# A change to a kernel

A Trainium2 kernel in Tile for eight cores. Each change is traced through the code before it is run; then its result is given, and at the end why.

## The inputs

From the reference program:

~~~python
D_MODEL = 1024
BATCH = 1
SEQ = 1024
DEPTH = 1
ATTN_HEADS = 8
HEAD_DIM = 64
ATTN_WIDTH = ATTN_HEADS * HEAD_DIM
Q_BLOCK = 128
POOL_WINDOWS = (2, 4, 8, 16)
POOL_GROUPS = len(POOL_WINDOWS)
POOL_WIDTH = D_MODEL - ATTN_WIDTH
POOL_GROUP_DIM = POOL_WIDTH // POOL_GROUPS
IN_WIDTH = 3 * ATTN_WIDTH + ATTN_HEADS + POOL_WIDTH
N_EXPERT_GROUPS = 4
EXPERTS_PER_GROUP = 8
TOP_K_EXPERT = 2
D_EXPERT = 256
N_MOD = 6
EPS = 1e-6
NEG_INF = -1e30
FGATE_BIAS_INIT = 3.0
kernel_name = "hybrid_fox_pool_hmoe_adaln"
_drawn_inputs = setup_float32
def setup_float32(seed: int = 0) -> dict:
    key = jax.random.key(0)
    ks = jax.random.split(key, 20)
    f32 = jnp.float32
    D, L = D_MODEL, DEPTH
    G, E, F = N_EXPERT_GROUPS, EXPERTS_PER_GROUP, D_EXPERT
    def nrm(k, shape, scale):
        return jax.random.normal(k, shape, f32) * scale
    return {
        "x": nrm(ks[0], (BATCH, SEQ, D), 1.0),
        "c": nrm(ks[1], (BATCH, D), 1.0),
        "norm_mix_g": 1.0 + nrm(ks[2], (L, D), 0.02),
        "norm_ffn_g": 1.0 + nrm(ks[3], (L, D), 0.02),
        "norm_final_g": 1.0 + nrm(ks[4], (D,), 0.02),
        "w_ada": nrm(ks[5], (L, D, N_MOD * D), 0.5 * D ** -0.5),
        "b_ada": nrm(ks[6], (L, N_MOD * D), 0.02),
        "w_in": nrm(ks[7], (L, D, IN_WIDTH), D ** -0.5),
        "b_fgate": FGATE_BIAS_INIT + nrm(ks[8], (L, ATTN_HEADS), 0.1),
        "w_pool": nrm(ks[9], (L, POOL_GROUPS, POOL_GROUP_DIM, POOL_GROUP_DIM), POOL_GROUP_DIM ** -0.5),
        "pool_scale": 1.0 + nrm(ks[10], (L, POOL_WIDTH), 0.1),
        "w_out": nrm(ks[11], (L, D, D), D ** -0.5),
        "w_router_group": nrm(ks[12], (L, D, G), D ** -0.5),
        "b_router_group": nrm(ks[13], (L, G), 0.01),
        "w_router_expert": nrm(ks[14], (L, G, D, E), D ** -0.5),
        "b_router_expert": nrm(ks[15], (L, G, E), 0.01),
        "w_expert_gate": nrm(ks[16], (L, G, E, D, F), D ** -0.5),
        "w_expert_up": nrm(ks[17], (L, G, E, D, F), D ** -0.5),
        "w_expert_down": nrm(ks[18], (L, G, E, F, D), F ** -0.5),
    }
def setup_float32(seed=0):
    import zlib
    import numpy as np
    out = dict(_drawn_inputs(seed))
    spreads = {}
    factors = {'norm_mix_g': 8.0,
     'norm_ffn_g': 5.44,
     'norm_final_g': 2.876,
     'b_fgate': 7.891,
     'b_router_group': 8.0,
     'b_router_expert': 8.0}
    for name, (base, spread) in spreads.items():
        noise = np.random.default_rng([zlib.crc32(name.encode()), seed]).standard_normal(out[name].shape)
        drawn = base * np.exp(spread * noise) if base else spread * noise
        out[name] = __import__('jax').numpy.asarray(drawn.astype(out[name].dtype))
    for name, factor in factors.items():
        out[name] = (out[name] * factor).astype(out[name].dtype)
    return out
def setup_inputs():
    return {k: jnp.asarray(v).astype(jnp.bfloat16) for k, v in setup_float32(0).items()}
~~~

## The kernel

This version passes the check below. Parts that the changes do not touch are left out, as marked.

~~~python
import contextlib
import numpy as np
import concourse.bass as bass
import concourse.tile as tile
from concourse import mybir
f32 = mybir.dt.float32
bf16 = mybir.dt.bfloat16
f16 = mybir.dt.float16
AF = mybir.ActivationFunctionType
ALU = mybir.AluOpType
AX = mybir.AxisListType
RG = [list(range(8))]
ALLAX = ("core_a", "core_b", "hbm")
EPS = 1e-6
BIG = 1e30
C = 24
LIM = C
H = C // 2
# ... lines 19 to 25 left out
def kernel(tc, ins, outs):
    nc = tc.nc
    PE, DV, AC, PL, SP = nc.tensor, nc.vector, nc.scalar, nc.gpsimd, nc.sync
# ... lines 29 to 33 left out
    def exchange(dst, src, pat, rearr):
        with tc.collective(replica_groups=RG, shared_outs=[dst], sems=1) as cc:
            (recv,) = cc.sems
            kw = {"rearrange": pat} if rearr else {"repeat": pat}
            inc = cc.remote_dma_broadcast_einops(dst, src, remote_sem=recv, **kw)
            cc.wait_inc(recv, inc, acquire=[dst])
    with contextlib.ExitStack() as es:
        cp = es.enter_context(tc.sbuf_pool(name="const", bufs=1))
        wk = es.enter_context(tc.sbuf_pool(name="work", bufs=2))
        pp = es.enter_context(tc.psum_pool(name="ps", bufs=2))
        es.enter_context(tc.manual_schedule())
        def psw(nm):
            return pp.tile([128, 1024], f32, name=nm, tag="w", bufs=2)
        def psn(nm):
            return pp.tile([128, 512], f32, name=nm, tag="n", bufs=2)
        def psa(nm):
            return pp.tile([128, 512], f32, name=nm, tag="acc", bufs=2)
# ... lines 51 to 55 left out
        AC.dma_start(out=stg[0:48, :], in_=ins["b_ada"][0, :].rearrange("(r f) -> r f", f=128))
# ... lines 57 to 60 left out
        AC.dma_start(out=stg[48:56, :], in_=ins["norm_mix_g"][0, :].rearrange("(r f) -> r f", f=128))
        AC.preload_act_table_set("natural_log_exp_and_others")
        AC.dma_start(out=stg[56:64, :], in_=ins["norm_ffn_g"][0, :].rearrange("(r f) -> r f", f=128))
        AC.dma_start(out=stg[64:68, :], in_=ins["pool_scale"][0, :].rearrange("(r f) -> r f", f=128))
# ... lines 65 to 76 left out
        identf = cp.tile([128, 128], f32, name="identf")
        PL.memset(identf[:], 1.0)
        PL.affine_select(out=identf[:], in_=identf[:], compare_op=ALU.is_equal, fill=0.0, base=0,
                         pattern=[[-1, 128]], channel_multiplier=1)
        ident = cp.tile([128, 128], bf16, name="ident")
        PL.tensor_copy(ident[:], identf[:])
# ... lines 83 to 88 left out
        PL.tensor_copy(ident16[:], identf[:])
# ... lines 90 to 94 left out
        onesf = cp.tile([128, 128], f32, name="onesf")
        PL.memset(onesf[:], 1.0)
        onesb = cp.tile([128, 128], bf16, name="onesb")
        PL.memset(onesb[:], 1.0)
        sg = cp.tile([128, 2], f32, name="sg")
        DV.tensor_scalar(sg[:, 0:1], ccb[:], -1.0, 80.0, ALU.mult, ALU.min)
        AC.activation(sg[:, 0:1], sg[:, 0:1], AF.Exp)
        ssq = cp.tile([128, 1], f32, name="ssq")
        jk = cp.tile([128, 1024], bf16, name="jk", tag="jk")
        AC.activation(jk[:], xo[:], AF.Square, scale=1.0 / 32, accum_out=ssq[:])
        DV.tensor_scalar_add(sg[:, 0:1], sg[:, 0:1], 1.0)
        DV.reciprocal(sg[:, 0:1], sg[:, 0:1])
        DV.tensor_tensor(sg[:, 1:2], sg[:, 0:1], ccb[:], ALU.mult)
        cact = cp.tile([128, 2], bf16, name="cact")
        DV.tensor_copy(cact[:, 0:1], sg[:, 1:2])
        DV.tensor_tensor(cact[:, 1:2], sg[:, 1:2], cact[:, 0:1], ALU.subtract)
        part = cp.tile([128, 33], f32, name="part")
        PL.tensor_scalar(ssq[:], ssq[:], EPS, None, ALU.add)
# ... lines 113 to 115 left out
        def xpose(j):
            pt = pp.tile([128, 8, 128], bf16, name=f"pt{j}", tag="n", bufs=2)
            for k in range(8):
                PE.transpose(pt[:, k], xs[:, j, 128 * k:128 * k + 128], ident[:])
            return pt
        def xevac(j, pt, eng):
            dst = xT[:, :, 16 + 128 * j:144 + 128 * j]
            if eng is DV:
                DV.tensor_copy(dst, pt[:])
            else:
                AC.activation(dst, pt[:], AF.Copy)
        pm = psa("pm")
# ... lines 128 to 131 left out
        pst = pp.tile([128, 128], bf16, name="pst", tag="acc", bufs=2)
        PE.transpose(pst[:, 0:68], stg[:], ident[0:68, 0:68])
        cols = cp.tile([128, 80], f32, name="cols")
        DV.tensor_copy(cols[:, 0:68], pst[:, 0:68])
        bada = cols[:, 0:48]
        g1, g2, psc = cols[:, 48:56], cols[:, 56:64], cols[:, 64:68]
        xevac(1, xpose(1), DV)
        after(SP.dma_start(out=xs[:, 2], in_=xv[:, 2]), part_i)
# ... lines 140 to 146 left out
        allp2 = cp.tile([128, 8, 64], f32, name="allp2", tag="allp2")
        cc2 = es.enter_context(contextlib.ExitStack())
        cx2 = cc2.enter_context(tc.collective(replica_groups=RG, shared_outs=[allp2[:]], sems=1))
# ... lines 150 to 152 left out
        mod = cp.tile([128, 48], f32, name="mod")
        sh_m, sc_m, gt_m = mod[:, 0:8], mod[:, 8:16], mod[:, 16:24]
        sh_f, sc_f, gt_f = mod[:, 24:32], mod[:, 32:40], mod[:, 40:48]
        DV.tensor_reduce(out=red[:], in_=allp[:, :, 0:32].rearrange("p r (n u) -> p n r u", u=2), op=ALU.add, axis=AX.XY)
        DV.tensor_tensor(mod[:, 0:16], red[:], bada[:, 0:16], ALU.add)
        gm = cp.tile([128, 8], f32, name="gm")
        DV.scalar_tensor_tensor(gm[:], sc_m, 1.0, g1, ALU.add, ALU.mult)
# ... lines 160 to 162 left out
        DV.tensor_tensor(r1s[:, :, 1], r1[:], r1s[:, :, 0], ALU.subtract)
        shs = cp.tile([128, 8, 2], bf16, name="shs")
        DV.tensor_copy(shs[:, :, 0], sh_m)
        DV.tensor_tensor(shs[:, :, 1], sh_m, shs[:, :, 0], ALU.subtract)
        after(SP.dma_start(out=wada[:, 2048:4096], in_=ins["w_ada"][0, :, 2048:4096]), r1_i)
# ... lines 168 to 178 left out
        SP.dma_start(out=fix[:].rearrange("p a b -> p (a b)"),
                     in_=fixd[bass.ds(pid_sp, 1), :].to_broadcast([128, 64]))
        wp = cp.tile([128, 4, 1024], bf16, name="wp", tag="wp")
        SP.dma_start(out=wp[:], in_=ins["w_out"][0, 512:1024, :].rearrange("(g p) d -> p g d", p=128))
# ... lines 183 to 185 left out
        prb = psw("prb")
        for j in range(8):
            for u in range(2):
                PE.matmul(prb[:, 128 * j:128 * j + 128], r1s[:, j, u:u + 1].to_broadcast([128, 128]), ident[:],
                          start=u == 0, stop=u == 1)
        pb = psa("pb")
# ... lines 192 to 196 left out
        for k in range(8):
            for u in range(2):
                PE.matmul(pb[:, 64:129], shs[:, k, u:u + 1].to_broadcast([128, 128]), win[:, k, 128:193],
                          start=k == 0 and u == 0, stop=False, skip_group_check=True)
        PE.matmul(pb[:, 128:129], onesb[0:1, :], bfg[:], start=False, stop=True, skip_group_check=True)
        whi = cp.tile([128, 8, 193], bf16, name="whi")
        wlo = cp.tile([128, 8, 193], bf16, name="wlo")
        for k in range(8):
            AC.activation(whi[:, k], win[:, k, 0:193], AF.Copy, scale=gm[:, k:k + 1])
            DV.scalar_tensor_tensor(wlo[:, k], win[:, k, 0:193], gm[:, k:k + 1], whi[:, k], ALU.mult, ALU.subtract)
            if k in (1, 3, 5):
                xevac(3 + k // 2, xpose(3 + k // 2), DV)
        bias = cp.tile([128, 66], f32, name="bias")
        DV.tensor_copy(bias[:, 1:66], pb[:, 64:129])
        DV.tensor_tensor(bias[:, 0:1], pb[:, 0:1], qsc[:, 0:1], ALU.mult)
        xevac(6, xpose(6), AC)
        xevac(7, xpose(7), DV)
        for h in range(2):
            AC.activation(RB[:, 512 * h:512 * h + 512], prb[:, 512 * h:512 * h + 512], AF.Copy, scale=qsc[:, 0:1])
        triu = cp.tile([128, 128], f32, name="triu")
        PL.memset(triu[:], 1.0)
        PL.affine_select(out=triu[:], in_=triu[:], compare_op=ALU.is_ge, fill=0.0, base=0,
                         pattern=[[1, 128]], channel_multiplier=-1)
        mask1 = cp.tile([128, 128], bf16, name="mask1")
        PL.memset(mask1[:], 0.0)
        PL.affine_select(out=mask1[:], in_=mask1[:], compare_op=ALU.is_ge, fill=BIG, base=0,
                         pattern=[[-1, 128]], channel_multiplier=1)
        QB = cp.tile([98, 1024], bf16, name="QB", tag="QB")
        PL.memset(QB[64:67, :], 1.0)
        xown = cp.tile([128, 8, 144], bf16, name="xown")
        RW = cp.tile([128, 144], f32, name="RW")
        xg32 = cp.tile([128, 8, 144], f32, name="xg32", tag="t1")
        xg = cp.tile([128, 2, 8, 144], bf16, name="xg", tag="xg")
        DV.tensor_copy(xown[:], xT[:, :, bass.ds(pid_dv * 128, 144)])
        DV.tensor_scalar_mul(RW[:], RBp[:, bass.ds(pid_dv * 128, 144)], qsc[:, 1:2])
        PL.tensor_tensor(xg32[:], xown[:], gm[:].unsqueeze(2).to_broadcast([128, 8, 144]), ALU.mult)
        PL.tensor_copy(xg[:, 0], xg32[:])
        PL.tensor_tensor(xg[:, 1], xg32[:], xg[:, 0], ALU.subtract)
        V = cp.tile([128, 8, 65], f32, name="V", tag="V")
        for j in range(8):
            pv = (psn if j % 2 else psa)(f"pv{j}")
# ... lines 238 to 243 left out
            DV.scalar_tensor_tensor(V[:, j], pv[:, 0:65], r1[:, j:j + 1], bias[:, 1:66], ALU.mult, ALU.add)
        z = V[:, :, 64]
        lt = cp.tile([128, 8, 2], f32, name="lt")
        DV.scalar_tensor_tensor(lt[:, :, 0], z, -1.0, z, ALU.mult, ALU.min)
        AC.activation(lt[:, :, 1], lt[:, :, 0], AF.Exp)
        AC.activation(lt[:, :, 1], lt[:, :, 1], AF.Ln, bias=1.0)
        lf = cp.tile([128, 8], f32, name="lf")
        DV.scalar_tensor_tensor(lf[:], z, 0.0, lt[:, :, 1], ALU.min, ALU.subtract)
        lfx = cp.tile([128, 8], f32, name="lfx")
        DV.memset(lfx[:, 0:1], 0.0)
        DV.tensor_tensor_scan(lfx[:, 1:8], onesf[:, 0:7], lf[:, 0:7], 0.0, ALU.mult, ALU.add)
# ... lines 255 to 264 left out
        def qk_out(pq, h):
            s = slice(512 * h, 512 * h + 512)
            T = wk.tile([128, 512], f32, name="T", tag="T")
            DV.tensor_tensor(T[:], pq[:], RB[:, s], ALU.mult)
            AC.activation(KK[64:128, s], T[64:128], AF.Identity, bias=bias[64:128, 0:1])
            DV.tensor_scalar(QQ[0:64, s], T[0:64], bias[0:64, 0:1], None, ALU.add)
            AC.activation(KK[0:64, s], T[64:128], AF.Identity, bias=bias[64:128, 0:1])
            DV.scalar_tensor_tensor(QQ[64:128, s], T[0:64], bias[0:64, 0:1], QQ[0:64, s], ALU.add, ALU.subtract)
            PL.tensor_copy(QB[0:64, s], QQ[0:64, s])
            DV.scalar_tensor_tensor(KB[0:64, s], T[64:128], bias[64:128, 0:1], KK[64:128, s], ALU.add, ALU.subtract)
        pq0 = psa("pq0")
        qk_mm(pq0, 0, range(0, 2))
        pf = psn("pf")
        PE.matmul(pf[:, 0:8], triu[:], lf[:], start=True, stop=False)
        PE.matmul(pf[:, 0:8], onesf[:], lfx[:], start=False, stop=True)
# ... lines 280 to 282 left out
        DV.tensor_tensor(fr[:], pf[:, 0:8], Fs[:, :, 0], ALU.subtract)
        DV.tensor_copy(Fs[:, :, 1], fr[:])
        DV.tensor_tensor(Fs[:, :, 2], fr[:], Fs[:, :, 1], ALU.subtract)
        qk_mm(pq0, 0, range(2, 5))
        prow = psw("prow")
        for j in range(8):
            PE.matmul(prow[0:3, 128 * j:128 * j + 128], Fs[:, j], ident[:], start=True, stop=True)
        for h in range(2):
            AC.activation(KB[64:67, 512 * h:512 * h + 512], prow[0:3, 512 * h:512 * h + 512], AF.Copy)
# ... lines 292 to 294 left out
        PL.tensor_tensor(VB[:], V[:, :, 0:64], VA[:], ALU.subtract)
        pq1 = psa("pq1")
# ... lines 297 to 300 left out
            SP.dma_start(out=wr[:, :, 4 + 8 * g:12 + 8 * g],
                         in_=ins["w_router_expert"][0, g].rearrange("(k p) e -> p k e", p=128))
        brow = cp.tile([1, 36], bf16, name="brow")
        SP.dma_start(out=brow[:, 0:4], in_=ins["b_router_group"][:, :])
        SP.dma_start(out=brow[:, 4:36], in_=ins["b_router_expert"][:].rearrange("o g e -> o (g e)"))
        gfb = cp.tile([128, 1024], bf16, name="gfb")
        SP.dma_start(out=gfb[:], in_=ins["norm_final_g"][:].partition_broadcast(128))
        wa = cp.tile([128, 8, 1024], bf16, name="wa", tag="xs")
        wav = ins["w_out"][0, 0:512, :].rearrange("(h p) d -> p h d", p=64)
        SP.dma_start(out=wa[0:64], in_=wav)
        SP.dma_start(out=wa[64:128], in_=wav)
        wgu = cp.tile([128, 4, 8, 512], bf16, name="wgu", tag="wgu")
        wd = cp.tile([128, 4, 2, 1024], bf16, name="wd", tag="wada")
        wgv = ins["w_expert_gate"].rearrange("o g e (k p) f -> p (o g e) k f", p=128)
        wuv = ins["w_expert_up"].rearrange("o g e (k p) f -> p (o g e) k f", p=128)
        wdv = ins["w_expert_down"].rearrange("o g e (k p) d -> p (o g e) k d", p=128)
        def load_gu(e):
            SP.dma_start(out=wgu[:, e, :, 0:256], in_=wgv[:, bass.ds(pid_sp * 4 + e, 1)].rearrange("p o k f -> p (o k) f"))
            SP.dma_start(out=wgu[:, e, :, 256:512], in_=wuv[:, bass.ds(pid_sp * 4 + e, 1)].rearrange("p o k f -> p (o k) f"))
        def load_wd(e):
            SP.dma_start(out=wd[:, e], in_=wdv[:, bass.ds(pid_sp * 4 + e, 1)].rearrange("p o k d -> p (o k) d"))
        for e in range(4):
            load_gu(e)
            load_wd(e)
        mx = cp.tile([128, 8, 4], f32, name="mx")
        A = cp.tile([128, 8, 128], bf16, name="A")
        P_, PT_, PO_, AH_, P1_ = {}, {}, {}, {}, {}
        def att_s(j):
            qs = slice(128 * j, 128 * j + 128)
            w = 128 * (j + 1)
            p1 = P1_[j] = psn(f"p1_{j}") if j < 3 else psw(f"p1_{j}")
            for b in range(0, w, 512):
                e = min(w, b + 512)
                PE.matmul(p1[:, b:e], QQ[:, qs], KK[:, b:e], start=True, stop=False)
# ... lines 335 to 346 stand in the diff
            for i in range(j + 1):
                PE.transpose(pt[:, i], P[:, 128 * i:128 * i + 128], ident16[:])
            PT = PT_[j] = wk.tile([128, 8, 128], f16, name="PTj", tag="PTj")
            m = (j + 2) // 2
            DV.tensor_copy(PT[:, 0:m], pt[:, 0:m])
            if j + 1 > m:
                AC.activation(PT[:, m:j + 1], pt[:, m:j + 1], AF.Copy)
        def att_v(j):
            po = psa(f"po{j}")
            PT = PT_[j]
            for i in range(j + 1):
                PE.matmul(po[:, 0:64], PT[:, i], VA[:, i], start=i == 0, stop=False)
# ... lines 359 to 365 stand in the diff
            PE.transpose(pa[:], AH_[j][:], ident[:])
            return AC.activation(A[:, j], pa[:], AF.Copy)
        U = cp.tile([128, 4, 144], f32, name="U")
        S4 = cp.tile([128, 4, 144], f32, name="S4")
        B1 = cp.tile([128, 4, 144], f32, name="B1")
        B2 = cp.tile([128, 4, 144], f32, name="B2")
        df = cp.tile([128, 4, 128], f32, name="df", tag="df")
        dh = cp.tile([128, 2, 4, 128], bf16, name="dh")
        mh = cp.tile([128, 2, 4, 128], bf16, name="mh")
        pus = []
        def pool_u(gs, mk):
            pu = mk(f"pu{gs[0]}")
            pus.append((gs, pu))
            for g in gs:
                n = 0
                for k in range(8):
                    for u in range(2):
                        PE.matmul(pu[:, 256 * (g % 2):256 * (g % 2) + 144], wu[:, k, 128 * g:128 * g + 128], xg[:, u, k],
                                  start=n == 0, stop=n == 15)
                        n += 1
        def pool_evac(i):
            gs, pu = pus[i]
            DV.tensor_tensor(U[:, gs[0]:gs[0] + 2], pu[:].rearrange("p (g x) -> p g x", g=2)[:, :, 0:144],
                             RW[:].unsqueeze(1).to_broadcast([128, 2, 144]), ALU.mult)
        def pool_sums():
            PL.tensor_tensor(B1[:, 1:4, 1:144], U[:, 1:4, 1:144], U[:, 1:4, 0:143], ALU.add)
            PL.tensor_tensor(B2[:, 2:4, 3:144], B1[:, 2:4, 3:144], B1[:, 2:4, 1:142], ALU.add)
            PL.tensor_tensor(S4[:, 0:1, 1:144], U[:, 0:1, 1:144], U[:, 0:1, 0:143], ALU.add)
            PL.tensor_tensor(S4[:, 1:2, 3:144], B1[:, 1:2, 3:144], B1[:, 1:2, 1:142], ALU.add)
            PL.tensor_tensor(B1[:, 3:4, 7:144], B2[:, 3:4, 7:144], B2[:, 3:4, 3:140], ALU.add)
            PL.tensor_tensor(S4[:, 2:3, 7:144], B2[:, 2:3, 7:144], B2[:, 2:3, 3:140], ALU.add)
            PL.tensor_tensor(S4[:, 3:4, 15:144], B1[:, 3:4, 15:144], B1[:, 3:4, 7:136], ALU.add)
            PL.tensor_tensor(S4[:, :, 16:32], S4[:, :, 16:32], fix[:], ALU.mult)
# ... lines 399 to 406 stand in the diff
                for u in range(2):
                    PE.matmul(pmx[:, 128 * g:128 * g + 128], wpool[:, g], dh[:, u, g], start=u == 0, stop=u == 1)
            mf = wk.tile([128, 512], f32, name="mf", tag="T")
# ... lines 410 to 417 stand in the diff
        ioi = cp.tile([128, 8, C], mybir.dt.int32, name="ioi")
        epsc = cp.tile([128, 1], f32, name="epsc")
# ... lines 420 to 525 stand in the diff
                    PE.matmul(mixv(d), wa[:, hh, 128 * d:128 * d + 128], AR[:, hh], start=False, stop=hh == 7,
# ... lines 527 to 542 stand in the diff
        send = cp.tile([128, 4, 8, 8, C], bf16, name="send", tag="xT")
# ... lines 544 to 554 stand in the diff
        mix_mm(3)
        post_mm(1)
# ... lines 557 to 570 stand in the diff
        DV.tensor_scalar(pen[:], lg[:, 0:4], sm[:, 0:1], -BIG, ALU.is_lt, ALU.mult)
        lem = cp.tile([128, 32], f32, name="lem")
        DV.tensor_tensor(lem[:].rearrange("p (g e) -> p g e", g=4), lg[:, 4:36].rearrange("p (g e) -> p g e", g=4),
                         pen[:].unsqueeze(2).to_broadcast([128, 4, 8]), ALU.add)
        t8 = cp.tile([128, 8], f32, name="t8")
# ... lines 576 to 592 stand in the diff
        e4 = cp.tile([128, 4], f32, name="e4")
        ex = cp.tile([128, 32], f32, name="ex")
        comb = cp.tile([128, 32], bf16, name="comb")
        combv = comb[:].rearrange("p (s e) -> p e s", e=4)
# ... lines 597 to 604 stand in the diff
                    k = k0 + kk
                    PE.matmul(pd[:, 256 * kk:256 * kk + 8 * C], h2[:, 128 * k:128 * k + 128],
# ... lines 607 to 618 stand in the diff
        def arrived(e):
            cc.wait_inc(cc.sems[e], incs[e], acquire=[rcv[:, e]])
        def weights():
# ... lines 622 to 627 stand in the diff
            DV.reciprocal(sm[:, 6:7], sm[:, 5:6])
            DV.tensor_scalar_mul(comb[:], ex[:], sm[:, 6:7])
        def combine_weights(e):
            for h in range(2):
                DV.tensor_tensor(OHW[:, e, h], OH[:, e, :, h * H:(h + 1) * H],
                                 combv[:, e].unsqueeze(2).to_broadcast([128, 8, H]), ALU.mult)
            pw = pp.tile([96, 2, 128], bf16, name=f"pw{e}", tag="n", bufs=2)
# ... lines 635 to 643 stand in the diff
            for ft in range(4):
# ... lines 645 to 677 stand in the diff
            fgu = cp.tile([128, 8, 512], bf16, name="fgu", tag="wgu")
            fwd = cp.tile([128, 2, 1024], bf16, name="fwd", tag="V")
            hT = cp.tile([128, 8, 128], bf16, name="hT", tag="KK")
            combx = cp.tile([128, 32], f32, name="combx")
            fa = cp.tile([128, 256], f32, name="fa")
            fb = cp.tile([128, 256], bf16, name="fb")
            fT = cp.tile([128, 2, 128], bf16, name="fT")
            flag = nc.values_load(over[0:1, 0:1], min_val=0, max_val=128,
                                  skip_runtime_bounds_check_because="a count of at most 128 tokens")
            with tc.If(flag > 0):
                DV.scalar_tensor_tensor(combx[:], pos[:], float(LIM), comb[:], ALU.is_gt, ALU.mult)
                pth = pp.tile([128, 8, 128], bf16, name="pth", tag="n", bufs=2)
                for k in range(8):
                    PE.transpose(pth[:, k], h2[:, 128 * k:128 * k + 128], ident[:])
                for k in range(8):
                    AC.activation(hT[:, k], pth[:, k], AF.Identity, bias=sh_f[:, k:k + 1])
                with tc.For_i(0, 32, 1) as i:
                    SP.dma_start(out=fgu[:, :, 0:256], in_=wgv[:, bass.ds(i, 1)].rearrange("p o k f -> p (o k) f"))
                    SP.dma_start(out=fgu[:, :, 256:512], in_=wuv[:, bass.ds(i, 1)].rearrange("p o k f -> p (o k) f"))
                    SP.dma_start(out=fwd[:], in_=wdv[:, bass.ds(i, 1)].rearrange("p o k d -> p (o k) d"))
                    pfg = psn("pfg")
                    for k in range(8):
                        PE.matmul(pfg[:], hT[:, k], fgu[:, k], start=k == 0, stop=k == 7)
                    AC.activation(fa[:], pfg[:, 0:256], AF.Silu)
                    DV.tensor_scalar_mul(fa[:], fa[:], combx[:, bass.ds(i, 1)])
                    DV.tensor_tensor(fb[:], fa[:], pfg[:, 256:512], ALU.mult)
                    pfT = pp.tile([128, 2, 128], bf16, name="pfT", tag="n", bufs=2)
                    for f in range(2):
                        PE.transpose(pfT[:, f], fb[:, 128 * f:128 * f + 128], ident[:])
                    DV.tensor_copy(fT[:], pfT[:])
                    for f in range(2):
                        DV.tensor_tensor(fwd[:, f], fwd[:, f], gtb[:], ALU.mult)
                    for f in range(2):
                        for hb in range(2):
                            PE.matmul(pys[hb][:], fT[:, f], fwd[:, f, 512 * hb:512 * hb + 512], start=False, stop=False,
                                      skip_group_check=True)
# ... lines 714 to 753 stand in the diff
        ccf = es.enter_context(contextlib.ExitStack())
# ... lines 755 to 769 stand in the diff
        SP.dma_start(out=out[0].rearrange("(n p) d -> p n d", p=128), in_=FO[:])
~~~

## The check

Each version is built for the chip and then run in the instruction-level simulator with its race detector on. The run must end, and the outputs must be finite and agree with the reference within bounds. A version can fail by a data race, a semaphore race, a deadlock, NaN or inf, wrong values, a read of memory that it has not written, or a refusal by the build. The simulator fills memory that was never written with NaN and refuses most reads of bytes that still belong to an earlier tile. Tile gives a tile its slot at its first write; tiles of one tag take their slots in the order in which the code first writes them, while other ready work may be reordered; a deadlock over slots is found when the kernel is built.

## Change 1, to the kernel above

~~~diff
--- before.py
+++ after.py
@@ -335,12 +335,12 @@
                 if e == w:
                     PE.matmul(p1[:, w - 128:w], ident[:], mask1[:], start=False, stop=False, skip_group_check=True)
                 PE.matmul(p1[:, b:e], QB[0:67, qs], KB[0:67, b:e], start=False, stop=True)
+        def att_m(j):
+            DV.tensor_reduce(out=mx[:, j, 1:2], in_=P1_[j][:, 0:128 * (j + 1)], op=ALU.min, axis=AX.X)
         def att_x(j):
             w = 128 * (j + 1)
-            p1 = P1_[j]
-            DV.tensor_reduce(out=mx[:, j, 1:2], in_=p1[:, 0:w], op=ALU.min, axis=AX.X)
             P = P_[j] = wk.tile([128, 1024], f16, name="P", tag="P")
-            AC.activation(P[:, 0:w], p1[:, 0:w], AF.Exp, scale=-1.0, bias=mx[:, j, 1:2], accum_out=mx[:, j, 2:3])
+            AC.activation(P[:, 0:w], P1_[j][:, 0:w], AF.Exp, scale=-1.0, bias=mx[:, j, 1:2], accum_out=mx[:, j, 2:3])
         def att_t(j):
             pt = pp.tile([128, 8, 128], f16, name=f"ptp{j}", tag="n", bufs=2)
             P = P_[j]
@@ -359,7 +359,7 @@
                 PE.matmul(po[:, 0:64], PT[:, i], VB[:, i], start=False, stop=i == j)
             DV.reciprocal(mx[:, j, 3:4], mx[:, j, 2:3])
             ah = AH_[j] = wk.tile([128, 128], bf16, name="ah")
-            AC.activation(ah[:, 0:64], po[:, 0:64], AF.Copy, scale=mx[:, j, 3:4])
+            DV.tensor_scalar_mul(ah[:, 0:64], po[:, 0:64], mx[:, j, 3:4])
             DV.scalar_tensor_tensor(ah[:, 64:128], po[:, 0:64], mx[:, j, 3:4], ah[:, 0:64], ALU.mult, ALU.subtract)
         def att_a(j):
             pa = pp.tile([128, 128], bf16, name=f"pa{j}", tag="acc", bufs=2)
@@ -399,8 +399,8 @@
         def pool_diff():
             for g, w in enumerate((2, 4, 8, 16)):
                 DV.scalar_tensor_tensor(df[:, g], S4[:, g, 16:144], 1.0 / w, U[:, g, 16:144], ALU.mult, ALU.subtract)
-            AC.activation(dh[:, 0], df[:], AF.Copy)
-            DV.tensor_tensor(dh[:, 1], df[:], dh[:, 0], ALU.subtract)
+            PL.tensor_copy(dh[:, 0], df[:])
+            PL.tensor_tensor(dh[:, 1], df[:], dh[:, 0], ALU.subtract)
         def pool_mix():
             pmx = psn("pmx")
             for g in range(4):
@@ -410,8 +410,8 @@
             DV.tensor_tensor(mf[:].rearrange("p (g t) -> p g t", g=4), pmx[:].rearrange("p (g t) -> p g t", g=4),
                              psc.unsqueeze(2).to_broadcast([128, 4, 128]), ALU.mult)
             mfv = mf[:].rearrange("p (g t) -> p g t", g=4)
-            AC.activation(mh[:, 0], mfv, AF.Copy)
-            DV.tensor_tensor(mh[:, 1], mfv, mh[:, 0], ALU.subtract)
+            PL.tensor_copy(mh[:, 0], mfv)
+            PL.tensor_tensor(mh[:, 1], mfv, mh[:, 0], ALU.subtract)
         gtc = cp.tile([128, 8], bf16, name="gtc")
         triub = cp.tile([128, 128], bf16, name="triub")
         iot = cp.tile([128, 8, C], bf16, name="iot")
@@ -420,106 +420,129 @@
         PL.memset(epsc[:], EPS)
         wrf = cp.tile([128, 8, 36], f32, name="wrf")
         browf = cp.tile([1, 36], f32, name="browf")
+        def mixv(d):
+            return pmix[d // 4][:, 512 * (d % 4 // 2) + 128 * (d % 2):512 * (d % 4 // 2) + 128 * (d % 2) + 128]
+        def mix_pool(b):
+            for d in (2 * b, 2 * b + 1):
+                for g in range(4):
+                    for u in range(2):
+                        PE.matmul(mixv(d), wp[:, g, 128 * d:128 * d + 128], mh[:, u, g],
+                                  start=d % 2 == 0 and g == 0 and u == 0, stop=False, skip_group_check=True)
+        red2 = cp.tile([128, 32], f32, name="red2")
+        gf2 = cp.tile([128, 8], f32, name="gf2")
+        wrg = cp.tile([128, 8, 36], f32, name="wrg")
+        crow = cp.tile([128, 36], f32, name="crow")
+        def mod_rest():
+            DV.tensor_reduce(out=red2[:], in_=allp2[:].rearrange("p r (n u) -> p n r u", u=2), op=ALU.add, axis=AX.XY)
+            DV.tensor_tensor(mod[:, 16:48], red2[:], bada[:, 16:48], ALU.add)
+            DV.scalar_tensor_tensor(gf2[:], sc_f, 1.0, g2, ALU.add, ALU.mult)
+            PL.tensor_tensor(wrg[:], wrf[:], gf2[:].unsqueeze(2).to_broadcast([128, 8, 36]), ALU.mult)
+            PL.tensor_copy(gtc[:], gt_f)
+        def router_offsets():
+            pcr = psa("pcr")
+            for k in range(8):
+                PE.matmul(pcr[:, 0:36], sh_f[:, k:k + 1].to_broadcast([128, 128]), wrf[:, k], start=k == 0, stop=False)
+            PE.matmul(pcr[:, 0:36], onesf[0:1, :], browf[:], start=False, stop=True)
+            DV.tensor_copy(crow[:], pcr[:, 0:36])
         att_s(3)
+        att_m(3)
+        att_x(3)
         qk_mm(pq1, 1, range(5, 8))
-        att_x(3)
         qk_out(pq1, 1)
         pm2 = psa("pm2")
         for i in range(32):
             PE.matmul(pm2[:, 2 * i:2 * i + 2], wada[:, 2048 + 128 * i:2176 + 128 * i], cact[:], start=True, stop=True)
         DV.tensor_copy(part2[:], pm2[:, 0:64])
         inc2 = cx2.remote_dma_broadcast_einops(allp2[:], part2[:], remote_sem=cx2.sems[0], repeat="R p f -> S p R f")
-        att_s(2)
-        att_t(3)
-        att_x(2)
-        pool_u((0, 1), psa)
-        att_s(7)
-        att_x(7)
-        att_s(6)
-        pool_evac(0)
-        att_x(6)
-        att_v(3)
-        pool_u((2, 3), psn)
-        att_t(2)
-        pool_evac(1)
-        pool_sums()
-        att_t(7)
-        att_s(5)
-        att_x(5)
-        att_v(2)
-        att_a(3)
-        att_v(7)
-        att_t(6)
-        att_s(4)
-        att_x(4)
-        att_a(2)
-        att_v(6)
-        att_a(7)
-        att_t(5)
-        att_s(1)
-        att_x(1)
         PL.tensor_copy(wrf[:], wr[:])
         PL.tensor_copy(browf[:], brow[:])
         PL.tensor_copy(triub[:], triu[:])
         PL.iota(ioi[:], pattern=[[0, 8], [1, C]], base=1, channel_multiplier=0)
         PL.tensor_copy(iot[:], ioi[:])
+        att_s(2)
+        att_m(2)
+        att_t(3)
+        att_x(2)
+        pool_u((0, 1), psa)
+        att_s(7)
+        att_m(7)
+        att_t(2)
+        att_v(3)
+        att_x(7)
+        pool_evac(0)
+        att_s(6)
+        att_m(6)
+        pool_u((2, 3), psa)
+        att_t(7)
+        att_x(6)
+        pool_evac(1)
+        pool_sums()
+        att_v(2)
+        att_a(3)
+        att_s(5)
+        att_m(5)
+        att_t(6)
+        att_x(5)
+        att_v(7)
+        att_a(2)
+        att_s(4)
+        att_m(4)
+        att_t(5)
+        att_x(4)
+        att_v(6)
+        att_a(7)
+        pool_diff()
+        att_s(1)
+        att_m(1)
+        att_t(4)
+        att_x(1)
+        att_v(5)
+        att_a(6)
+        pool_mix()
+        att_s(0)
+        att_m(0)
+        att_t(1)
+        att_x(0)
         cx2.wait_inc(cx2.sems[0], inc2, acquire=[allp2[:]])
         cc2.close()
         AR = cp.tile([128, 8, 128], bf16, name="AR")
         cc3 = es.enter_context(contextlib.ExitStack())
         cx3 = cc3.enter_context(tc.collective(replica_groups=RG, shared_outs=[AR[:]], sems=1))
-        att_v(5)
-        att_a(6)
-        att_t(4)
-        att_s(0)
-        att_x(0)
-        pool_diff()
         att_v(4)
         att_a(5)
-        att_t(1)
+        att_t(0)
+        pmix = [psw("pmix0"), psw("pmix1")]
+        mix_pool(0)
         att_v(1)
-        pool_mix()
         att_a(4)
-        att_t(0)
+        mix_pool(1)
         att_v(0)
         att_a(1)
+        mix_pool(2)
         att_a(0)
+        mod_rest()
         inc3 = cx3.remote_dma_broadcast_einops(AR[:], A[:], remote_sem=cx3.sems[0], rearrange="R p S f -> S p R f")
         cx3.wait_inc(cx3.sems[0], inc3, acquire=[AR[:]])
         cc3.close()
-        pmix = [psw("pmix0"), psw("pmix1")]
-        def mixv(d):
-            return pmix[d // 2][:, 128 * (d % 2):128 * (d % 2) + 128]
-        def mix_pool(b):
-            for d in (2 * b, 2 * b + 1):
-                for g in range(4):
-                    for u in range(2):
-                        PE.matmul(mixv(d), wp[:, g, 128 * d:128 * d + 128], mh[:, u, g],
-                                  start=d % 2 == 0 and g == 0 and u == 0, stop=False, skip_group_check=True)
-        mix_pool(0)
-        mix_pool(1)
-        red2 = cp.tile([128, 32], f32, name="red2")
-        DV.tensor_reduce(out=red2[:], in_=allp2[:].rearrange("p r (n u) -> p n r u", u=2), op=ALU.add, axis=AX.XY)
-        DV.tensor_tensor(mod[:, 16:48], red2[:], bada[:, 16:48], ALU.add)
-        gf2 = cp.tile([128, 8], f32, name="gf2")
-        DV.scalar_tensor_tensor(gf2[:], sc_f, 1.0, g2, ALU.add, ALU.mult)
-        wrg = cp.tile([128, 8, 36], f32, name="wrg")
-        DV.tensor_tensor(wrg[:], wrf[:], gf2[:].unsqueeze(2).to_broadcast([128, 8, 36]), ALU.mult)
-        DV.tensor_copy(gtc[:], gt_f)
+        mix_pool(3)
+        router_offsets()
+        gtb = cp.tile([128, 1024], bf16, name="gtb", tag="jk")
+        for h in range(2):
+            pgt = psn(f"pgt{h}")
+            for k in range(4):
+                PE.matmul(pgt[:, 128 * k:128 * k + 128], gtc[:, 4 * h + k:4 * h + k + 1].to_broadcast([128, 128]), ident[:],
+                          start=True, stop=True)
+            AC.activation(gtb[:, 512 * h:512 * h + 512], pgt[:], AF.Copy)
+        def scale_wd(e):
+            for f in range(2):
+                DV.tensor_tensor(wd[:, e, f], wd[:, e, f], gtb[:], ALU.mult)
+        scale_wd(0)
         x2 = cp.tile([128, 8, 128], f32, name="x2")
-        pmix += [psn("pmix2"), psn("pmix3")]
-        mix_pool(2)
-        mix_pool(3)
-        pcr = psa("pcr")
-        for k in range(8):
-            PE.matmul(pcr[:, 0:36], sh_f[:, k:k + 1].to_broadcast([128, 128]), wrf[:, k], start=k == 0, stop=False)
-        PE.matmul(pcr[:, 0:36], onesf[0:1, :], browf[:], start=False, stop=True)
-        crow = cp.tile([128, 36], f32, name="crow")
-        DV.tensor_copy(crow[:], pcr[:, 0:36])
         sq2 = cp.tile([128, 8, 128], bf16, name="sq2", tag="xg")
         x2g = cp.tile([128, 8, 128], bf16, name="x2g", tag="KK")
-        pr2 = psa("pr2")
-        plg = psa("plg")
+        prl = psn("prl")
+        pr2, plg = prl[:, 0:1], prl[:, 64:100]
+        px = pp.tile([128, 1024], bf16, name="px", tag="n", bufs=2)
         def mix_mm(b):
             for d in (2 * b, 2 * b + 1):
                 for hh in range(8):
@@ -527,16 +550,18 @@
                               skip_group_check=True)
         def mix_post(b):
             for d in (2 * b, 2 * b + 1):
-                i = DV.scalar_tensor_tensor(x2[:, d], mixv(d), gt_m[:, d:d + 1], xown[:, d, 16:144], ALU.mult, ALU.add)
+                DV.scalar_tensor_tensor(x2[:, d], mixv(d), gt_m[:, d:d + 1], xown[:, d, 16:144], ALU.mult, ALU.add)
             AC.activation(sq2[:, 2 * b:2 * b + 2], x2[:, 2 * b:2 * b + 2], AF.Square)
             for d in (2 * b, 2 * b + 1):
-                AC.activation(x2g[:, d], x2[:, d], AF.Copy, scale=gf2[:, d:d + 1])
-            return i
+                if b == 3:
+                    DV.tensor_scalar_mul(x2g[:, d], x2[:, d], gf2[:, d:d + 1])
+                else:
+                    AC.activation(x2g[:, d], x2[:, d], AF.Copy, scale=gf2[:, d:d + 1])
         def post_mm(b):
             for d in (2 * b, 2 * b + 1):
-                PE.matmul(pr2[:, 0:1], sq2[:, d], onesb[:, 0:1], start=d == 0, stop=d == 7)
+                PE.matmul(pr2, sq2[:, d], onesb[:, 0:1], start=d == 0, stop=d == 7, skip_group_check=True)
             for d in (2 * b, 2 * b + 1):
-                PE.matmul(plg[:, 0:36], x2[:, d], wrg[:, d], start=d == 0, stop=d == 7)
+                PE.matmul(plg, x2[:, d], wrg[:, d], start=False, stop=d == 7, skip_group_check=True)
             for d in (2 * b, 2 * b + 1):
                 PE.transpose(px[:, 128 * d:128 * d + 128], x2g[:, d], ident[:])
         rcv = cp.tile([128, 4, 8, 8, C], bf16, name="rcv")
@@ -544,11 +569,15 @@
         yrv = [cp.tile([96, 2, 2, 1024], bf16, name=f"yrv{i}", tag=("wu", "wp")[i]) for i in range(2)]
         es4 = es.enter_context(contextlib.ExitStack())
         cc = es4.enter_context(tc.collective(replica_groups=RG, shared_outs=[rcv[:], yrv[0][:], yrv[1][:]], sems=8))
+        pys = [psa("pya"), psa("pyb")]
+        def residual(b):
+            for d in (2 * b, 2 * b + 1):
+                PE.matmul(pys[d // 4][:, 128 * (d % 4):128 * (d % 4) + 128], x2[:, d], identf[:], start=d % 4 == 0,
+                          stop=False, skip_group_check=True)
         mix_mm(0)
         mix_post(0)
         mix_mm(1)
         mix_post(1)
-        px = pp.tile([128, 1024], bf16, name="px", tag="w", bufs=2)
         mix_mm(2)
         post_mm(0)
         mix_post(2)
@@ -557,14 +586,16 @@
         mix_post(3)
         post_mm(2)
         post_mm(3)
+        for b in range(4):
+            residual(b)
         r2 = cp.tile([128, 2], f32, name="r2")
-        AC.activation(r2[:, 0:1], pr2[:, 0:1], AF.Ln, scale=1.0 / 1024, bias=epsc[:])
+        AC.activation(r2[:, 0:1], pr2, AF.Ln, scale=1.0 / 1024, bias=epsc[:])
         AC.activation(r2[:, 1:2], r2[:, 0:1], AF.Exp, scale=-0.5)
         r2c = r2[:, 1:2]
         h2 = cp.tile([128, 1024], bf16, name="h2", tag="QQ")
         AC.activation(h2[:], px[:], AF.Copy, scale=r2c)
         lg = cp.tile([128, 36], f32, name="lg")
-        DV.scalar_tensor_tensor(lg[:], plg[:, 0:36], r2c, crow[:], ALU.mult, ALU.add)
+        DV.scalar_tensor_tensor(lg[:], plg, r2c, crow[:], ALU.mult, ALU.add)
         sm = cp.tile([128, 16], f32, name="sm")
         DV.reduce_max(sm[:, 0:1], lg[:, 0:4], axis=AX.X)
         pen = cp.tile([128, 4], f32, name="pen")
@@ -576,17 +607,17 @@
         DV.max(t8[:], lem[:])
         sel = cp.tile([128, 32], bf16, name="sel")
         DV.tensor_scalar(sel[:], lem[:], t8[:, 1:2], None, ALU.is_ge)
-        ppos = psa("ppos")
+        ppos = psn("ppos")
         PE.matmul(ppos[:, 0:32], triub[:], sel[:], start=True, stop=True)
         PE.matmul(ppos[0:1, 64:96], onesb[:, 0:1], sel[:], start=False, stop=True, skip_group_check=True)
         DV.tensor_scalar_mul(sm[:, 1:2], sm[:, 0:1], -1.0)
         DV.tensor_scalar_mul(sm[:, 3:4], t8[:, 0:1], -1.0)
         pos = cp.tile([128, 32], bf16, name="pos")
+        cnt = cp.tile([1, 32], f32, name="cnt")
         DV.tensor_tensor(pos[:], ppos[:, 0:32], sel[:], ALU.mult)
+        DV.tensor_copy(cnt[:], ppos[0:1, 64:96])
         cmax = cp.tile([1, 2], f32, name="cmax")
         over = cp.tile([1, 1], mybir.dt.int32, name="over")
-        DV.reduce_max(cmax[:, 0:1], ppos[0:1, 64:96], axis=AX.X)
-        DV.tensor_scalar(over[:], cmax[:, 0:1], float(LIM), 0.0, ALU.subtract, ALU.max)
         OH = cp.tile([128, 4, 8, C], bf16, name="OH")
         posv = pos[:].rearrange("p (s e) -> p e s", e=4)
         ysb = cp.tile([96, 4, 2, 1024], bf16, name="ysb", tag="xs")
@@ -597,8 +628,12 @@
         OHW = cp.tile([128, 4, 2, 8, H], bf16, name="OHW", tag="KB")
         Wc = cp.tile([96, 4, 2, 128], bf16, name="Wc", tag="QB")
         incs = {}
+        shb = cp.tile([128, 8], bf16, name="shb")
+        PL.tensor_copy(shb[:], sh_f)
+        for e in range(4):
+            (DV if e == 0 else PL).tensor_tensor(OH[:, e], iot[:], posv[:, e].unsqueeze(2).to_broadcast([128, 8, C]),
+                                                 ALU.is_equal)
         def dispatch(e):
-            DV.tensor_tensor(OH[:, e], iot[:], posv[:, e].unsqueeze(2).to_broadcast([128, 8, C]), ALU.is_equal)
             for k0, nk, mk in ((0, 4, psw), (4, 2, psn), (6, 2, psn)):
                 pd = mk(f"pd{e}_{k0}")
                 for kk in range(nk):
@@ -607,12 +642,10 @@
                               OH[:, e].rearrange("p s q -> p (s q)"), start=True, stop=True)
                 src = pd[:].rearrange("p (k x) -> p k x", k=nk)[:, :, 0:8 * C].rearrange("p k (s q) -> p k s q", s=8)
                 dst = send[:, e].rearrange("p s k q -> p k s q")[:, k0:k0 + nk]
-                if nk == 2:
-                    for kk in range(2):
-                        AC.activation(dst[:, kk], src[:, kk], AF.Identity, bias=sh_f[:, k0 + kk:k0 + kk + 1])
+                if nk == 4:
+                    AC.activation(dst, src, AF.Copy)
                 else:
-                    for kk in range(4):
-                        DV.tensor_scalar(dst[:, kk], src[:, kk], sh_f[:, kk:kk + 1], None, ALU.add)
+                    DV.tensor_copy(dst, src)
             incs[e] = cc.remote_dma_broadcast_einops(
                 rcv[:, e].rearrange("p r k q -> p r (k q)"), send[:, e].rearrange("p r k q -> p r (k q)"),
                 remote_sem=cc.sems[e], rearrange="R p S f -> S p R f")
@@ -622,6 +655,8 @@
             AC.activation(e4[:], lg[:, 0:4], AF.Exp, bias=sm[:, 1:2], accum_out=sm[:, 2:3])
             AC.activation(ex[:], lem[:], AF.Exp, bias=sm[:, 3:4])
             AC.preload_act_table(AF.Silu)
+            DV.reduce_max(cmax[:, 0:1], cnt[:], axis=AX.X)
+            DV.tensor_scalar(over[:], cmax[:, 0:1], float(LIM), 0.0, ALU.subtract, ALU.max)
             DV.tensor_tensor(ex[:], ex[:], sel[:], ALU.mult)
             DV.reduce_sum(sm[:, 4:5], ex[:], axis=AX.X)
             DV.tensor_tensor(sm[:, 5:6], sm[:, 4:5], sm[:, 2:3], ALU.mult)
@@ -635,9 +670,6 @@
             for h in range(2):
                 PE.transpose(pw[:, h], OHW[:, e, h].rearrange("p s q -> p (s q)"), ident[:])
             DV.tensor_copy(Wc[:, e], pw[:])
-        def scale_wd(e):
-            for f in range(2):
-                DV.tensor_tensor(wd[:, e, f], wd[:, e, f], gtb[:], ALU.mult)
         ACT_ = {}
         def gate_up(e):
             pg = psw(f"pg{e}")
@@ -645,33 +677,40 @@
                 for k in range(8):
                     PE.matmul(pg[:, 256 * ft:256 * ft + 8 * C].rearrange("p (h r q) -> p h r q", h=2, r=8),
                               wgu[:, e, k, 128 * ft:128 * ft + 128],
-                              rcv[:, e, :, k].rearrange("p r (h q) -> p h r q", h=2), start=k == 0, stop=k == 7)
-            pgv = pg[:].rearrange("p (f x) -> p f x", f=4)[:, :, 0:8 * C]
+                              rcv[:, e, :, k].rearrange("p r (h q) -> p h r q", h=2),
+                              start=ft % 2 == 0 and k == 0, stop=False, skip_group_check=True)
+                    PE.matmul(pg[:, 256 * ft + 192:256 * ft + 193], wgu[:, e, k, 128 * ft:128 * ft + 128], shb[:, k:k + 1],
+                              start=False, stop=k == 7, skip_group_check=True)
+            gb = wk.tile([128, 4], f32, name="gb")
+            DV.tensor_copy(gb[:], pg[:].rearrange("p (f x) -> p f x", f=4)[:, :, 192])
             sl = wk.tile([128, 2, 8 * C], f32, name="sl", tag="T")
-            AC.activation(sl[:], pgv[:, 0:2], AF.Silu)
             act = ACT_[e] = wk.tile([128, 2, 8 * C], bf16, name="act")
-            DV.tensor_tensor(act[:], sl[:], pgv[:, 2:4], ALU.mult)
+            for f in range(2):
+                AC.activation(sl[:, f], pg[:, 256 * f:256 * f + 8 * C], AF.Silu, bias=gb[:, f:f + 1])
+            for f in range(2):
+                DV.scalar_tensor_tensor(act[:, f], pg[:, 256 * f + 512:256 * f + 512 + 8 * C], gb[:, 2 + f:3 + f], sl[:, f],
+                                        ALU.add, ALU.mult)
         def down(e):
             act = ACT_[e]
             for h in range(2):
+                yw = None if h == 0 else psw(f"yw{e}")
                 for hb in range(2):
-                    yp = psn(f"yp{e}_{h}_{hb}")
+                    yp = psn(f"yp{e}_{hb}")[0:96, :] if h == 0 else yw[0:96, 512 * hb:512 * hb + 512]
                     for f in range(2):
-                        PE.matmul(yp[0:96, :], act[:, f, 96 * h:96 * h + 96],
+                        PE.matmul(yp, act[:, f, 96 * h:96 * h + 96],
                                   wd[:, e, f, 512 * hb:512 * hb + 512], start=f == 0, stop=f == 1)
                     dst = ysb[:, e, h, 512 * hb:512 * hb + 512]
                     if hb:
-                        AC.activation(dst, yp[0:96, :], AF.Copy)
+                        AC.activation(dst, yp, AF.Copy)
                     else:
-                        DV.tensor_copy(dst, yp[0:96, :])
+                        DV.tensor_copy(dst, yp)
             incs[4 + e] = cc.remote_dma_broadcast_einops(
                 yrv[e // 2][:, e % 2].rearrange("p h f -> p (h f)"), ysb[:, e].rearrange("p h f -> p (h f)"),
                 remote_sem=cc.sems[4 + e], rearrange="R (S q) f -> S (R q) f")
-        pys = [psa("pya"), psa("pyb")]
         def combine(e):
             cc.wait_inc(cc.sems[4 + e], incs[4 + e], acquire=[yrv[e // 2][:, e % 2]])
-            for h in range(2):
-                for hb in range(2):
+            for hb in range(2):
+                for h in range(2):
                     PE.matmul(pys[hb][:], Wc[:, e, h], yrv[e // 2][:, e % 2, h, 512 * hb:512 * hb + 512],
                               start=False, stop=e == 3 and h == 1, skip_group_check=True)
         def overflow():
@@ -714,40 +753,30 @@
         dispatch(0)
         dispatch(1)
         dispatch(2)
+        weights()
+        arrived(0)
+        gate_up(0)
         dispatch(3)
-        for hb in range(2):
-            for k in range(4):
-                PE.matmul(pys[hb][:, 128 * k:128 * k + 128], x2[:, 4 * hb + k], identf[:], start=k == 0, stop=False,
-                          skip_group_check=True)
-        gtb = cp.tile([128, 1024], bf16, name="gtb", tag="jk")
-        pgt = psw("pgt")
-        for k in range(8):
-            PE.matmul(pgt[:, 128 * k:128 * k + 128], gtc[:, k:k + 1].to_broadcast([128, 128]), ident[:],
-                      start=True, stop=True)
-        weights()
-        AC.activation(gtb[:], pgt[:], AF.Copy)
-        for e in range(4):
+        scale_wd(1)
+        for e in range(1, 4):
             arrived(e)
-        gate_up(0)
-        scale_wd(0)
         gate_up(1)
         down(0)
         combine_weights(0)
-        scale_wd(1)
+        scale_wd(2)
         gate_up(2)
         down(1)
         combine_weights(1)
-        scale_wd(2)
+        scale_wd(3)
         combine(0)
+        combine_weights(2)
         gate_up(3)
         down(2)
-        combine_weights(2)
-        scale_wd(3)
+        combine_weights(3)
         combine(1)
         down(3)
-        combine_weights(3)
+        combine(2)
         overflow()
-        combine(2)
         combine(3)
         es4.close()
         FO = cp.tile([128, 8, 1024], bf16, name="FO", tag="xT")
@@ -755,15 +784,16 @@
         cxf = ccf.enter_context(tc.collective(replica_groups=RG, shared_outs=[FO[:]], sems=1))
         fj = cp.tile([128, 1024], f32, name="fj", tag="t1")
         fs = cp.tile([128, 4], f32, name="fs")
-        AC.activation(fj[:, 0:512], pys[0][:], AF.Square, scale=1.0 / 32, accum_out=fs[:, 0:1])
-        AC.activation(fj[:, 512:1024], pys[1][:], AF.Square, scale=1.0 / 32, accum_out=fs[:, 1:2])
-        DV.tensor_tensor(fs[:, 2:3], fs[:, 0:1], fs[:, 1:2], ALU.add)
-        PL.tensor_scalar(fs[:, 2:3], fs[:, 2:3], EPS, None, ALU.add)
+        fz = cp.tile([128, 1024], f32, name="fz", tag="xg")
+        for hb in range(2):
+            s = slice(512 * hb, 512 * hb + 512)
+            AC.activation(fj[:, s], pys[hb][:], AF.Square, scale=1.0 / 32, accum_out=fs[:, hb:hb + 1])
+            DV.tensor_tensor(fz[:, s], pys[hb][:], gfb[:, s], ALU.mult)
+        DV.scalar_tensor_tensor(fs[:, 2:3], fs[:, 0:1], EPS, fs[:, 1:2], ALU.add, ALU.add)
         PL.tensor_tensor(fs[:, 3:4], fs[:, 2:3], mhalf[:], ALU.pow)
         fo = cp.tile([128, 1024], bf16, name="fo", tag="KK")
-        for hb in range(2):
-            s = slice(512 * hb, 512 * hb + 512)
-            DV.scalar_tensor_tensor(fo[:, s], pys[hb][:], fs[:, 3:4], gfb[:, s], ALU.mult, ALU.mult)
+        DV.tensor_scalar_mul(fo[:, 0:512], fz[:, 0:512], fs[:, 3:4])
+        AC.activation(fo[:, 512:1024], fz[:, 512:1024], AF.Copy, scale=fs[:, 3:4])
         incf = cxf.remote_dma_broadcast_einops(FO[:], fo[:], remote_sem=cxf.sems[0], repeat="R p f -> S p R f")
         cxf.wait_inc(cxf.sems[0], incf, acquire=[FO[:]])
         ccf.close()
~~~

### Trace

1. Hunks in order.
 - `att_m` split from `att_x`; P1_ tiles (tags "n"/"w"), `mx`.
 - `ah` evacuation moves from ACT to DVE; `po` in tag "acc".
 - `dh`, `mh` splits move to Pool, SBUF only.
 - Schedule rewritten: `pu2` goes to "acc"; `pmix` becomes two "w" tiles; `mod_rest`, `gtb` (tag "jk", via `pgt0/1` in "n") and `scale_wd(0)` move earlier; `pr2` and `plg` share `prl` ("n"); `px` goes to "n".
 - `mix_post(3)` scales on DVE; `post_mm` flags change.
 - `pys` and `residual` move before routing; `ppos` to "n"; `cnt` added.
 - `shb`, all of `OH` made up front; `dispatch` drops the shift.
 - `gate_up` gains a bias column 192, `gb`; `down` uses `yw` in "w"; `combine` loops swapped.
 - Main order changes; `fz` (tag "xg") in the final norm.

2. PSUM space: "w" 2×2 banks, "n" 2×1, "acc" 2×1, eight in all, unchanged. `px` is 1024 bf16 = 2048 bytes, one bank, so it fits "n".

3. Can tag "n" run out? `att_s(2)` writes p1_2, `att_t(3)` writes and evacuates ptp3, `att_x(2)` ends p1_2; ptp2 then has a slot. Middle: p1_1 with ptp4, then `att_x(1)` ends p1_1, and pmx follows after `att_v(5)`. p1_0 with ptp1, `att_x(0)`, then ptp0. Next pgt0, pgt1 (read by ACT), then prl and px both live until `lg` and `h2`. `ppos` is first written after both reads in code. pd0_4 and pd0_6 follow `pos` and `cnt`. Never three live.

4. Tag "w": p1_3, p1_7, p1_6, p1_5, p1_4 are each finished by their `att_x` before the next `att_s` of that tag. pmix0 is written at `mix_pool(0)`, after `att_x(4)`, pmix1 at `mix_pool(2)`. Both end in `mix_post`, before pd0_0. Later pd, pg and yw are read inside the function that writes them. No cycle.

5. Tag "acc": pu0 lives across `att_v(3)` (po3 takes the other slot), `pool_evac(0)` ends it, then pu2 goes in; `pool_evac(1)` ends that before po2. pcr ends at `crow`. pya and pyb are first written in `residual` and stay live to the end; is there a later `psa`? `ppos` is now `psn`, pr2/plg left this tag, and the overflow branch uses "n" only. None remains.

6. Work rings of two. P: P3, P2 (before `att_t(2)`), P7 after it, and so on. PTj: PT3, PT2; `att_v(3)` frees one for PT7; PT6 comes after `att_v(2)`; PT1 after `att_v(5)`, PT0 after `att_v(4)`. ah: ah3, ah2, `att_a(3)` before ah7, `att_a(2)` before ah6; at the tail ah4, `att_a(5)`, ah1, `att_a(4)`, ah0, `att_a(1)`. Each third tile has a freed slot.

7. Written-bits in pmix: d=0,1 go to columns 0 and 128 (bank 0), d=2,3 to 512 and 640 (bank 1). `start=d % 2 == 0 and g == 0 and u == 0` starts once per bank; d=1 finds clear bits and overwrites. `mix_mm` adds afterwards. Correct.

8. `plg` never has start. Does it inherit stale data? For d=0, `PE.matmul(pr2, ..., start=d == 0` runs first in prl's bank. The Trainium skill's PSUM page says a first matmul clears the bits of the whole 2 KiB bank on the quadrants it writes, here all 128 partitions. Columns 64:100 are then clear, so the first `plg` overwrites and d=1..7 add; pr2 at d=1 adds because start is false. px transposes clear another bank only.

9. `residual`: d=0 and d=4 start pya and pyb, d=1..3 overwrite columns 128, 256, 384 with clear bits. `combine` and overflow all use start False and add. Moving overflow after `combine(2)` only reorders a sum. With hb outside, each bank still ends at e=3, h=1.

10. `gate_up`: ft=0,k=0 starts bank 0, columns 0:192; column 192 with start False finds its bit clear and overwrites; k=1..7 adds. ft=1,k=0 writes 256:448 without start, bits clear, overwrite; column 448 likewise. ft=2 starts bank 1; the last column is 960 < 1024. Columns 0:192 never see stop; the PSUM page states stop has no effect, and the group check is skipped. `gb` reads columns 192, 448, 704, 960: gate 0, gate 1, up 0, up 1. Silu takes `gb[:, f]`, the up half `gb[:, 2 + f]` with offset 512+256f. Right pairing.

11. Is the shift equivalent? Before, every slot, empty ones too, got sh_f, then the weights. Now W·x plus W·sh_f for every column. `send` is now an unrounded copy of bf16 `h2`; `shb` rounds the shift to bf16, an error of the same size as the earlier rounding of the sum. Overflow builds `hT` from `h2` with `sh_f`, unchanged. No wrong value here.

12. `dispatch` copies: source k, s, q (strides 256, 24, 1), destination strides 24, 192, 1: three free dims, equal counts. Pool operands: `dh`, `mh`, `wrg`, `gtc`, `shb`, `OH` all SBUF, so the rule that Pool cannot touch PSUM is kept. Is `is_equal` legal on Pool in `tensor_tensor`? The Trainium skill does not say; no printed line forbids it. It stays a small build risk.

13. Writers before readers: `mod_rest` follows `cx2.wait_inc` and `cc2.close()`; `wrf` and `browf` are copied earlier on Pool from DMAs queued before `wa` on SP. `cnt` is written before `weights()`, which makes `over`, and `overflow()` comes later. `gtb` precedes `scale_wd(0)`; each wd[e] is scaled before `down(e)`: 0 early, 1 after `dispatch(3)`, 2 before `down(1)`, 3 before `down(2)`.

14. Can `scale_wd(0)` block DVE for ever? It needs `load_wd(0)` on SP, whose slot "wada" waits for pm2's matmuls, earlier on PE. pm2 waits on nothing after `scale_wd(0)`. No earlier tile of tag "wgu" is printed. No cycle appears in the printed lines.

15. Semaphores: `arrived(0)` now comes before `dispatch(3)`. It needs every peer's `dispatch(0)`, which each issues before its own wait, so no circular wait. sems[0..7] each serve one send and one wait. A peer's write to rcv[:, 3] may meet local reads of rcv[:, 0]; the slices are disjoint 1536-element runs. `combine(2)` waits on sends of `down(2)`, all issued earlier. Every Wc[e] precedes its combine.

16. Final norm: ACT Square and DVE multiply both read pys[hb] with no data dependency. Is this a bank collision? Two engines reading one bank do collide on the chip, per the PSUM page, but Tile orders same-bank pairs of two engines by its bank tracker; `att_t` has the same shape, DVE and ACT reading one-bank `pt`. Closed by generated semaphores. `fz` is 4096 bytes in "xg" (4608), after sq2's reads. `fs` sums fs0+EPS+fs1, the same value. Both halves of `fo` read SBUF.

17. ACT tables: Silu is preloaded in `weights()` after both Exps; later ACT work is Copy, Silu, Identity, Square. The `down` banks: DVE reads hb 0, ACT hb 1, different banks.

18. Nothing found fails. The riskiest new access is the never-started `plg` in `prl`, closed by `start=d == 0` on pr2 issued ahead of it; next are Pool's `is_equal` and the early `arrived(0)`. The forecast is a pass.

Verdict before the run: it passes the check (chance of passing: 83 in 100).

### Result

The version was refused by the build.

~~~text
AssertionError: tensor_tensor on nc.gpsimd: is_equal with in0 dt.bfloat16, in1 dt.bfloat16 and out dt.bfloat16 has no Pool-engine datapath: with a floating-point out the Pool engine runs only pow, or add, subtract and mult on floating-point inputs (neuron-cc: NCC_IBIR766 "the Pool engine only supports pow/add/subtract/mult for float TensorTensor", or NCC_IXCG966 / NCC_IXCG083 when in0 is a 32- or 64-bit integer); use nc.vector.tensor_tensor
~~~

## Trying a fix

The message refuses a `tensor_tensor` on `nc.gpsimd` with `is_equal`, in0, in1 and out all bfloat16: with a floating-point out, Pool runs only `pow`, `add`, `subtract` and `mult`. The new loop issues `(DV if e == 0 else PL).tensor_tensor(OH[:, e], iot[:], ...)`, so e = 1, 2 and 3 go to Pool, and `iot`, `pos` and `OH` are declared bf16. Before the change `dispatch` made the same comparison on DVE. Step 12 raised the question and left it as a build risk. The repair can put all four comparisons on an engine that has them. DVE accepts the same operands, and the loop can stay ahead of the dispatches. The other printed Pool `tensor_tensor` calls use add, subtract, mult or pow, so none repeats the slip.

~~~diff
--- before.py
+++ after.py
@@ -632,6 +632,5 @@
         PL.tensor_copy(shb[:], sh_f)
         for e in range(4):
-            (DV if e == 0 else PL).tensor_tensor(OH[:, e], iot[:], posv[:, e].unsqueeze(2).to_broadcast([128, 8, C]),
-                                                 ALU.is_equal)
+            DV.tensor_tensor(OH[:, e], iot[:], posv[:, e].unsqueeze(2).to_broadcast([128, 8, C]), ALU.is_equal)
         def dispatch(e):
             for k0, nk, mk in ((0, 4, psw), (4, 2, psn), (6, 2, psn)):
~~~

All four comparisons use the form that the passing kernel ran on DVE, so the refusal goes. They stand after the write of `pos` and before `dispatch(0)`, and wait on nothing later, so no cycle arises and no space is added. The remaining risk is a second fault that the build had not reached: the bias columns in `gate_up`, the never-started `plg`, or the new tile order. The trace closed those, so a pass is likely. Chance of passing: 80 in 100.

The patched version passed the check.

The run confirms that the build takes all four comparisons on DVE and that the rest of the change passes the check; the patched version was not run on a chip. The patch cures the fault for the check. It gives up the move of three of the four comparisons to Pool, but keeps all of `OH` made ahead of the dispatches. Each comparison could instead be issued on DVE inside `dispatch`, where it stood before the change.

## Why change 1 failed

The rule that decides is the message's: a Pool `tensor_tensor` with a floating-point out is limited to pow, or to add, subtract and mult on floating-point inputs. It is not taken from a skill page. Before the change these comparisons were protected by their engine, DVE, in `dispatch`; their operands and operation have stayed the same.

On a chip. The build refuses this version, so no program exists and nothing reaches a chip.

The trace in hindsight. Step 12 went wrong. It asked whether the comparison is legal on Pool and answered "no printed line forbids it", so the absence of a rule was taken as near-permission, and step 18 still forecast a pass. The printed lines held a warning: every Pool `tensor_tensor` printed in the passing kernel is add, subtract, mult or pow, while its Pool `is_equal` appears only as `compare_op` in `affine_select`, a different instruction.

Step 16 closes the bank question of the Square and the multiply through Tile's tracker. The refused build could not show that; the patched version keeps those lines, and in the simulator they pass.

To carry over. When an elementwise `tensor_tensor` moves to Pool, check its ALU operation together with the operand dtypes, not only that the operands are in SBUF: with a floating-point out, the message allows only pow, or add, subtract and mult on floating-point inputs.
